# A change to a kernel

A Trainium2 kernel in raw Bass. Each change is traced through the code before it is run; then its result is given, and at the end why.

## The inputs

From the reference program:

~~~python
D_MODEL = 1024
BATCH = 1
SEQ = 512
DEPTH = 2
HEAD_DIM = 64
N_RET = 6
N_NSA = 6
N_KV = 2
HPG = N_NSA // N_KV
N_GM = 4
GM_DIM = 64
RET_W = N_RET * HEAD_DIM
NSA_W = N_NSA * HEAD_DIM
GM_W = N_GM * GM_DIM
MIX_W = RET_W + NSA_W + GM_W
RET_CHUNK = 128
CMP_LEN = 32
CMP_STRIDE = 16
SEL_BLOCK = 64
N_SEL = 16
WINDOW = 512
Q_BLOCK = 128
GM_CHUNK = 128
N_BUCKETS = 32
MAX_DISTANCE = 128
ROPE_THETA = 10000.0
D_FF = -(-8 * D_MODEL // (3 * 256)) * 256
SPLIT_SIZES = (RET_W, RET_W, RET_W, RET_W, NSA_W, 3 * 2 * N_KV * HEAD_DIM, 3 * N_NSA, 2 * GM_W)
IN_W = sum(SPLIT_SIZES)
EPS = 1e-6
BIG = 1e9
NEG = -1e30
GRID_W = 64
CTX_LEN = 256
N_MIXERS = 2
N_DN_LAYERS = (DEPTH + N_MIXERS - 1) // N_MIXERS
N_DA_LAYERS = DEPTH // N_MIXERS
DN_HEADS = 8
DN_DK = 128
DN_DV = 128
DN_CONV = 5
DN_CHUNK = 64
DA_HEADS = 8
DA_DIM = 64
DA_QBLOCK = 128
ROPE_BASE = 10000.0
FFN_HIDDEN = -(-(8 * D_MODEL) // (3 * 256)) * 256
DEEPNORM_ALPHA = (2.0 * DEPTH) ** 0.25
LN_EPS = 1e-5
def setup_inputs(seed=0):
    out = dict(first_inputs(seed))
    for name, value in second_inputs(seed + 1).items():
        if name != "x":
            out[name + "_2"] = value
    return out
def setup_inputs(seed=0):
    import zlib
    import numpy as np
    out = dict(_drawn_inputs(seed))
    spreads = {}
    factors = {'nsa_q_gain': 8.0,
     'nsa_k_gain': 8.0,
     'gm_b': 6.254,
     'ffn_norm': 2.891,
     'ada_b_2': 6.155,
     'dn_norm_g_2': 31.318,
     'da_lambda_2': 4.493,
     'da_subln_g_2': 30.404,
     'rel_bias': 2.91}
    for name, (base, spread) in spreads.items():
        noise = np.random.default_rng([zlib.crc32(name.encode()), seed]).standard_normal(out[name].shape)
        drawn = base * np.exp(spread * noise) if base else spread * noise
        out[name] = jnp.asarray(drawn.astype(out[name].dtype))
    for name, factor in factors.items():
        out[name] = (out[name] * factor).astype(out[name].dtype)
    return out
~~~

## The kernel

This version passes the check below. Parts that the changes do not touch are left out, as marked.

~~~python
import math
import numpy as np
import concourse.bass as bass
from concourse import mybir
from concourse.alu_op_type import AluOpType as ALU
F32 = mybir.dt.float32
F32R = mybir.dt.float32r
ACT = mybir.ActivationFunctionType
AX = mybir.AxisListType
P = 128
EPS = 1e-6
D = 1024
KT = D // P
SEQ = 512
CTX = 256
NT1 = SEQ // P
NT2 = (SEQ + CTX) // P
DEPTH = 2
HD = 64
# ... lines 20 to 24 left out
QUARTERS = 4
# ... lines 26 to 37 left out
HALF = 4
SM = {}
# ... lines 40 to 42 left out
    SM[_name] = (_at, _n)
# ... lines 44 to 53 left out
    out, at = {}, 0
# ... lines 55 to 72 left out
        self.tensor, self.at, self.end = tensor, start, end
    def take(self, *shape):
        n = int(np.prod(shape))
        start, self.at = self.at, self.at + n
# ... lines 77 to 90 left out
def cols(table, tile, name, *shape):
    at, n = table[name]
    v = tile[:, at:at + n]
    if len(shape) == 2:
        v = v.rearrange("p (a b) -> p a b", b=shape[1])
    return v
class Semaphores:
    def __init__(self, nc):
# ... lines 99 to 101 left out
        self.loaded = sem("loaded")
# ... lines 103 to 209 left out
        self.mods_loaded = sem("mods_loaded")
# ... lines 211 to 239 left out
def build(nc, T):
    k = Ctx()
    k.nc, k.T = nc, T
    k.later = []
    k.dve_piece = 0
    S = Semaphores(nc)
    k.S = S
# ... lines 247 to 259 left out
    with nc.sbuf_tensor("arena", [P, ARENA], F32) as arena:
# ... lines 261 to 265 left out
    k.ring, k.ring_lo, k.hi = [[v[:, PIECE * i:PIECE * (i + 1)] for i in range(n)]
                               for v, n in ((pieces_in, RING), (pieces_lo, RING), (pieces_hi, 2))]
# ... lines 268 to 271 left out
    k.value = lambda v: bass.AP(xt_mem, v.offset, v.ap)
# ... lines 273 to 279 left out
    k.ident = cols(C0, k.c0, "ident")
    k.ones = cols(C0, k.c0, "ones")
    k.small = common.take(256)
# ... lines 283 to 291 left out
    k.sm = lasting.take(N_SM)
# ... lines 293 to 304 left out
    k.eps = k.small[:, 255:256]
    k.both = lambda nt: (k.xTh, k.xTl) if nt > NT1 else (k.x1h, k.x1l)
# ... lines 307 to 340 left out
    with nc.Block() as block:
        @block.sync
        def _(sp):
            src = T["pieces"]
            for i in range(RING):
# ... lines 346 to 348 left out
                sp.dma_start(k.ring[i], src[i]).then_inc(S.full[i], 16)
            with sp.Fori(1, N_PIECES // RING) as turn:
                for i in range(RING):
                    sp.wait_ge(S.empty[i], 1)
                    sp.sem_clear(S.empty[i])
                    sp.dma_start(k.ring[i], src[bass.ds(turn * RING + i, 1)]
                                 .rearrange("a p n -> (a p) n")).then_inc(S.full[i], 16)
            for i in range(N_PIECES % RING):
                sp.wait_ge(S.empty[i], 1)
                sp.sem_clear(S.empty[i])
                sp.dma_start(k.ring[i], src[N_PIECES - N_PIECES % RING + i]).then_inc(S.full[i], 16)
        @block.tensor
        def _(pe):
            e = Chained(pe, S.pe_chain)
            for layer in range(DEPTH):
                k.layer = layer
# ... lines 365 to 367 left out
            second_pe(k, e, slot)
        @block.scalar
        def _(act):
            e = Chained(act, S.act_chain)
            setup_act(k, e)
            for layer in range(DEPTH):
                k.layer = layer
                if layer:
                    act.dma_start(k.sm, T["small1"][bass.ds(layer, 1)].rearrange("a p n -> (a p) n")).then_inc(S.loaded, 16)
                for stage_act, arg in ((in_t_act, None), (in_tok_act, None), (retention_act, None), (out_act, None), (ffn1_act, None)):
                    stage_act(k, e, arg)
                    stage_end(k, e, "act")
            second_act(k, e)
        @block.vector
        def _(dve):
            e = Chained(dve, S.dve_chain)
            setup_dve(k, e)
            for layer in range(DEPTH):
                k.layer = layer
# ... lines 387 to 392 left out
        def _(pool):
            e = Chained(pool, S.pool_chain)
            for _layer in range(DEPTH):
# ... lines 396 to 440 left out
def split_dve(k, e, n, with_lo=True):
    dve, S = e.eng, k.S
    i = k.dve_piece % RING
    k.dve_piece += 1
    if n >= 2:
        dve.wait_ge(S.piece_used, n - 1)
    dve.wait_ge(S.full[i], 16)
    dve.sem_clear(S.full[i])
    e.link(dve.tensor_copy(k.hi[n % 2], k.ring[i]))
    if with_lo:
        split_lo_dve(k, e, n, i)
    return i
# ... lines 453 to 484 left out
def setup_act(k, e):
    act, S, T = e.eng, k.S, k.T
# ... lines 487 to 490 left out
    act.dma_start(k.sm, T["small1"][0]).then_inc(S.loaded, 16)
# ... lines 492 to 505 left out
def setup_dve(k, e):
    dve, S = e.eng, k.S
    e.link(dve.memset(k.eps, EPS))
# ... lines 509 to 514 left out
    S = k.S
# ... lines 516 to 520 left out
    S = k.S
# ... lines 522 to 525 left out
    S = k.S
    act.wait_ge(S.line_ready, 2)
    act.dma_start(k.T["line"].rearrange("h (a b) -> h a b", b=512), k.line).then_inc(S.spilled, 16)
def hankel_act(k, act):
    S = k.S
    act.wait_ge(S.spilled, 16)
    for h in range(N_NSA):
        act.dma_start(k.hankel[:, h, :], bass.AP(k.T["line"].tensor, h * 1024, [[1, P], [1, 896]])).then_inc(S.hankel_loaded, 16)
# ... lines 534 to 536 left out
def flips_pe(k, pe, h):
    S = k.S
# ... lines 539 to 543 left out
    flip = cols(C1, k.c1, "flip")
    for i, (at, n) in enumerate(((0, 512), (512, 384))):
        last = pe.matmul(k.ps[:, flip_bank(h) + i, 0:n], flip, k.hankel[:, h, at:at + n], start=True, stop=True)
    last.then_inc(S.flip_ps, 1)
def flips_dve(k, dve, h):
    S = k.S
# ... lines 550 to 554 left out
        at = 415 - P * i
# ... lines 556 to 558 left out
    def __init__(self, nt, banks=(4, 5, 6, 7), groups=(range(KT),)):
# ... lines 560 to 566 left out
class TurnPe:
    def __init__(self, k, pe, src, turn, released, source=None, made=None, made_from=0):
        self.k, self.pe, self.src, self.turn, self.released, self.n = k, pe, src, turn, released, 0
        self.source, self.made, self.made_from = source, made, made_from
    def upto(self, count):
        ahead = len(self.turn.banks)
        while self.n < min(count, len(self.turn.jobs)):
# ... lines 574 to 580 left out
            for t in range(m):
                last = self.pe.transpose(self.turn.bank(self.k, self.n)[:, t * P:(t + 1) * P],
                                         self.src[:, t0 + t, kt * P:(kt + 1) * P], self.k.ident)
# ... lines 584 to 590 left out
def turn_scaled_act(k, e, dst, turn, scale=None, before={}):
    act, S = e.eng, k.S
    for n, kt, t0, span in turn.each():
        for step in before.get(n, ()):
            step()
        act.wait_ge(S.tr_done, n + 1)
        act.activation(dst[0][:, kt, span], turn.bank(k, n), ACT.Copy,
                       scale=scale(kt) if scale else 1.0).then_inc(S.x_hi_ready, 1)
def turn_scaled_dve(k, e, dst, turn, scale=None, halfway=None, before={}):
    dve, S = e.eng, k.S
    for n, kt, t0, span in turn.each():
        if halfway and n == len(turn.jobs) // 2:
            halfway()
        for step in before.get(n, ()):
            step()
        hi, lo = dst[0][:, kt, span].bitcast(F32), dst[1][:, kt, span]
        dve.wait_ge(S.x_hi_ready, n + 1)
        if scale:
            ins = dve.scalar_tensor_tensor(lo, turn.bank(k, n), scale(kt), hi, ALU.mult, ALU.subtract)
# ... lines 610 to 618 stand in the diff
def turn_shifted_dve(k, e, dst, turn, before={}):
    dve, S = e.eng, k.S
    def rest(n):
        _, kt, t0, span = turn.each()[n]
        lo = dst[1][:, kt, span]
        dve.wait_ge(S.x_hi_ready, n + 1)
        dve.tensor_tensor(lo, k.value(lo), dst[0][:, kt, span].bitcast(F32), ALU.subtract).then_inc(S.x_lo_ready, 1)
    for n, kt, t0, span in turn.each():
        for step in before.get(n, ()):
            step()
        dve.wait_ge(S.tr_taken_act, n + 1)
        dve.tensor_copy(dst[0][:, kt, span], k.value(dst[1][:, kt, span])).then_inc(S.x_hi_ready, 1)
# ... lines 631 to 634 left out
FFN1_TURN = Turn(NT1, banks=(5, 6, 7))
def squares_act(k, e, spare, added=None):
    act, S = e.eng, k.S
    act.activation(k.small[:, 254:255], k.eps, ACT.Sqrt)
# ... lines 639 to 645 left out
    act.activation(k.small[:, 12:16], k.small[:, 8:12], ACT.Sqrt).then_inc(S.std_ready, 1)
def squares_dve(k, e):
    dve, S = e.eng, k.S
    dve.wait_ge(S.squares_ready, NT1)
# ... lines 650 to 668 stand in the diff
    if k.layer == 0:
        bias_line_pe(k, pe)
    if k.layer:
        spin_pe(k, pe, k.bias[:, 0, :], 3, 2)
    pe.wait_ge(S.normed_ready, NT1)
    turn = TurnPe(k, pe, k.hn, IN_TURN, S.x_lo_ready)
    turn.upto(4)
    for g in range(13):
        if g % 2 == 0:
            w = take_split(k, pe, slot, g // 2)
        if k.layer == 0 and g in FLIPS_AT:
            for h in (g - 6, g - 5):
                flips_pe(k, pe, h)
        if k.layer == 0 and 2 <= g < 4:
            pe.wait_ge(S.line_ready, g - 1)
        if g == 12:
            if k.layer == 0:
# ... lines 686 to 704 left out
        at = NG_AT + 2 * NG * kt
# ... lines 706 to 714 left out
        last = pe.transpose(k.ps[:, 5, 2 * NG * t:2 * NG * (t + 1)], k.tmp[0:2 * NG, t * P:(t + 1) * P],
                            k.ident[0:2 * NG, 0:2 * NG])
    last.then_inc(k.S.ng_turned, 1)
def pair(v, *index):
    return tuple(part[(slice(None),) + index] for part in v)
def in_t_act(k, e, _):
    act, S = e.eng, k.S
# ... lines 722 to 728 stand in the diff
            act.wait_ge(S.ng_done, 1)
            act.activation(k.tmp[0:2 * NG, 0:512], k.ps[0:2 * NG, 4, :], ACT.Copy).then_inc(S.ng_copied, 1)
            act.wait_ge(S.ng_summed, 1)
            act.activation(k.gates[:, :, :], k.gates[:, :, :], ACT.Sigmoid).then_inc(S.gates_ready, 1)
# ... lines 733 to 736 left out
def in_t_dve(k, e, _):
    dve, S = e.eng, k.S
    first = FirstPiece(k, e)
    rms_dve(k, e, "attn_norm", IN_TURN, {0: [first.quarter], 4: [first.quarter]})
    first.rest()
    if k.layer == 0:
        bias_line_dve(k, dve)
    for n in range(1, 6):
        split_dve(k, e, n)
        if k.layer == 0 and n >= 4:
            flips_dve(k, dve, 2 * n - 8)
            flips_dve(k, dve, 2 * n - 7)
    piece = split_dve(k, e, 6, with_lo=False)
# ... lines 750 to 752 left out
    if k.layer == 0:
        flips_dve(k, dve, 4)
        flips_dve(k, dve, 5)
    dve.tensor_scalar(k.gains[:, 0:1], cols(SM, k.sm, "q_gain"), HD ** -0.5, None, ALU.mult)
    dve.tensor_copy(k.gains[:, 1:4], cols(SM, k.sm, "k_gain"))
    ws = cols(SM, k.sm, "ws", 4, P)
    mask = cols(C1, k.c1, "causal")
    dve.wait_ge(S.c1_loaded, 16 * (k.layer + 1))
# ... lines 761 to 766 left out
    for h in range(N_NSA):
        ins = dve.tensor_scalar(k.gates[:, 0, 3 * h:3 * h + 1], k.gates[:, 0, 3 * h:3 * h + 1],
                                cols(C1, k.c1, "valid"), None, ALU.mult)
# ... lines 770 to 773 left out
def in_tok_pe(k, e, slot):
    pe, S = e.eng, k.S
    nn = len(NORM_GROUPS)
    def statistics(n):
# ... lines 778 to 780 left out
        pe.matmul(k.ps[:, n % 4, :], cols(C1, k.c1, "blk"), k.tmpv(n), start=True, stop=True).then_inc(S.stat_done, 1)
# ... lines 782 to 802 left out
def in_tok_act(k, e, _):
    act, S = e.eng, k.S
# ... lines 805 to 812 left out
    for n in range(12):
        if n + 1 < nn:
            square(n + 1)
        if n < nn:
# ... lines 817 to 819 left out
            act.activation(k.stdv(n), k.ps[:, n % 4, :], ACT.Sqrt, bias=k.eps).then_inc(S.nstd_ready, 1)
# ... lines 821 to 825 left out
        elif c == 1:
            act.activation(out[:, 0:384], ps[:, 0:384], ACT.Silu)
# ... lines 828 to 830 left out
def in_tok_dve(k, e, _):
    dve, S = e.eng, k.S
# ... lines 833 to 840 left out
    def rotate(r):
# ... lines 842 to 844 left out
        e.link(dve.tensor_tensor(k.rstdv, k.tt[:, r, :], cols(C1, k.c1, "cos"), ALU.mult))
        e.link(dve.tensor_tensor(k.swapped[:, r, :], k.swapped[:, r, :], cols(C1, k.c1, "sin"), ALU.mult))
        e.link(dve.tensor_tensor(k.tt[:, r, :], k.rstdv, k.swapped[:, r, :], ALU.add))
    FirstPiece(k, e).rest()
    for n in range(N_POST):
        if n % 2 == 0 and n // 2 + 1 < 6:
            split_dve(k, e, n // 2 + 1)
# ... lines 852 to 856 left out
    S = k.S
# ... lines 858 to 872 left out
    S = k.S
# ... lines 874 to 880 left out
    S = k.S
# ... lines 882 to 887 left out
        last = pe.matmul(k.ps[0:N_CMP, 7, 64 + 64 * g:128 + 64 * g], k.hidc[0:64, 2 + g, 0:N_CMP], w2v[0:64, :],
                         start=True, stop=True)
# ... lines 890 to 895 left out
def compress_act(k, act):
    S = k.S
# ... lines 898 to 910 left out
    act.activation(k.kcstd[:, 0:N_CMP], k.ps[:, 7, 256:256 + N_CMP], ACT.Sqrt, bias=k.eps).then_inc(S.kn_std, 1)
def compress_inputs_dve(k, dve, e):
    S = k.S
# ... lines 914 to 931 left out
    S = k.S
# ... lines 933 to 955 left out
    pe, S = e.eng, k.S
# ... lines 957 to 1000 left out
    act, S = e.eng, k.S
# ... lines 1002 to 1010 left out
    dve, S = e.eng, k.S
# ... lines 1012 to 1057 left out
    pe, S = e.eng, k.S
# ... lines 1059 to 1105 left out
def nsa_act(k, e, _):
    act, S = e.eng, k.S
    for s in range(N_PAIRS + 2):
        if 1 <= s <= N_PAIRS:
            v = s - 1
            nk = pair_keys(v)
            for g in range(2):
# ... lines 1113 to 1115 left out
                act.activation(k.pexp(v, g)[:, 0:nk], k.sneg(v, g)[:, 0:nk], ACT.Exp,
                               bias=k.nmax[:, 2 * v + g:2 * v + g + 1], scale=-1.0).then_inc(S.p_ready, 1)
# ... lines 1118 to 1128 left out
    dve, S = e.eng, k.S
# ... lines 1130 to 1173 left out
    pool, S = e.eng, k.S
# ... lines 1175 to 1188 left out
def rows_pe(k, e, slot, xT, nt, chunks, turn=None):
    pe, S = e.eng, k.S
# ... lines 1191 to 1220 left out
ROWS_TURN = {nt: Turn(nt, groups=(range(0, 4), range(4, KT))) for nt in (NT1, NT2)}
def out_pe(k, e, slot):
    turn = TurnPe(k, e.eng, k.mix, ROWS_TURN[NT1], k.S.x_lo_ready, made=k.S.head_scaled, made_from=RET_AT // P)
# ... lines 1224 to 1228 left out
    S = k.S
    turn_scaled_act(k, e, (k.x1h, k.x1l), ROWS_TURN[NT1], before={3: [lambda: retention_root_act(k, e.eng)]})
    cond_act(k, e, _)
    squares_act(k, e, k.back_x[:, 0:D], S.mm_taken)
def out_dve(k, e, _):
    first = FirstPiece(k, e)
    turn_scaled_dve(k, e, (k.x1h, k.x1l), ROWS_TURN[NT1], halfway=lambda: split_dve(k, e, 1),
                    before={**{q: [first.quarter] for q in range(QUARTERS)}, 4: [lambda: retention_scaled_dve(k, e.eng, e)]})
# ... lines 1237 to 1241 left out
    dve, S = e.eng, k.S
# ... lines 1243 to 1248 left out
def ffn_pe(k, e, slot, xT, hs, nt, between=None, late=None, turn=None):
    pe, S = e.eng, k.S
# ... lines 1251 to 1259 left out
        last = product3(k, pe, k.ps[:, 4 * (1 - c) + t, :], pair(hs[j % len(hs)], slice(t * P, (t + 1) * P)),
                        pair(w, slice(512 * (f % 4), 512 * (f % 4) + 512)), f == 0, f == FT - 1)
# ... lines 1262 to 1300 left out
def ffn_act(k, e, silu, hid, hs, nt, between=None, late=None):
    act, S = e.eng, k.S
    for f in range(FT):
# ... lines 1304 to 1306 left out
        act.activation(silu[:, f % 2, 0:nt * P], k.ps[:, 2 * (f % 2), 0:nt * P], ACT.Silu).then_inc(S.silu_ready, 1)
# ... lines 1308 to 1324 left out
def ffn_dve(k, e, silu, hid, hs, nt, finish, between=None, late=None, turn=None, normed=False):
    dve, S = e.eng, k.S
# ... lines 1327 to 1344 left out
    for c in range(2):
        for f in range(FT):
# ... lines 1347 to 1350 left out
            if n < FT + 12:
                if f % 4 == 1 and n < FT + 11:
                    piece = split_dve(k, e, n, with_lo=False)
                if (f % 4 == 2 or f == FT - 1) and n < FT + 11:
                    split_lo_dve(k, e, n, piece)
            if c == 1 and f == FT - 1:
                split_dve(k, e, FT + 11)
# ... lines 1358 to 1366 left out
ADA_AT = tuple(range(21))
# ... lines 1368 to 1372 left out
def ada_load_act(k, act, n):
    S = k.S
    buffer = n % 2 if n < len(ADA_AT) else 0
    before = n - 2 if n < len(ADA_AT) else n - 1
    if before >= 0:
        act.wait_ge(S.ada_row0, before + 1)
        act.wait_ge(S.ada_row1, before + 1)
    act.dma_start(k.ada_raw[buffer], k.T["ada"][bass.ds(k.layer * ADA_PIECES + n, 1)].rearrange("a p n -> (a p) n")).then_inc(
        S.ada_here[buffer], 16)
def ada_add(k, eng, n, row, added):
    S = k.S
# ... lines 1384 to 1397 left out
    S = k.S
# ... lines 1399 to 1406 left out
    S = k.S
# ... lines 1408 to 1411 left out
        last = pe.transpose(k.ps[:, bank, P * blk:P * blk + P], k.ada_out[:, group, P * blk:P * blk + P], k.ident)
    last.then_inc(S.ada_tr, 1)
def ada_take_dve(k, dve, group):
    S = k.S
# ... lines 1416 to 1420 left out
    S = k.S
# ... lines 1422 to 1425 left out
def ffn1_pe(k, e, slot):
    pe, S = e.eng, k.S
# ... lines 1428 to 1441 left out
    turn = TurnPe(k, pe, k.hn, FFN1_TURN, S.x_lo_ready)
    turn.upto(3)
    ffn_pe(k, e, slot, k.both(NT1), k.hs_ring, NT1, between, late, turn)
    pe.wait_ge(S.mm_taken, NT1)
    spin_pe(k, pe, k.bias[:, 0, :], 6, 3)
def cond_act(k, e, _):
    act, S, T = e.eng, k.S, k.T
# ... lines 1449 to 1451 left out
    act.activation(k.cond, k.cond, ACT.Silu).then_inc(S.cond_ready, 1)
# ... lines 1453 to 1457 left out
def ffn1_act(k, e, _):
    act, S, T = e.eng, k.S, k.T
# ... lines 1460 to 1462 left out
    def late(j):
# ... lines 1464 to 1468 left out
        if j == FT + 4:
            act.wait_ge(S.ada_taken, 3)
            if k.layer == DEPTH - 1:
                act.dma_start(k.x[:, 4:6, :], T["ctx"].rearrange("(t p) d -> p t d", p=P)).then_inc(S.loaded, 16)
# ... lines 1473 to 1491 stand in the diff
    def between(f):
        if f in ADA_TAKEN_AT:
            ada_take_dve(k, dve, ADA_TAKEN_AT.index(f))
        if f in ADA_TURNED_AT:
# ... lines 1496 to 1508 left out
    ffn_dve(k, e, k.silu, k.hid, k.hs_ring, NT1, lambda n: add_dve(k, e, (n,), lambda n: (n + 4) % 8), between, late,
            lambda before: rms_dve(k, e, "ffn_norm", FFN1_TURN, before))
    squares_dve(k, e)
def place2(k, arena, arena_end, x_mem):
# ... lines 1513 to 1517 left out
    k.mod_all = lasting.take(DEPTH * 96)
    k.modcol = k.mod_all.rearrange("p (l w a b) -> p l w a b", l=DEPTH, w=6, b=2)
    k.rt = lasting.take(2, 512)
    k.c2 = lasting.take(N_C2)
# ... lines 1522 to 1525 left out
    k.dn = a.take(N_DN)
# ... lines 1527 to 1530 left out
    k.wab = k.hs[:, 1, 1, :].rearrange("p (k c) -> p k c", c=2 * N_WAB)
# ... lines 1532 to 1539 left out
    k.wab_raw = k.vT[2][:, 0:KT * N_WAB].rearrange("p (k c) -> p k c", c=N_WAB)
# ... lines 1541 to 1593 left out
FFN_TURN = {nt: Turn(nt) for nt in (NT1, NT2)}
def mod_scale(k, layer, which):
    return lambda kt, t0: k.modcol[:, layer, 3 * which + 1, kt, t0 // 4:t0 // 4 + 1]
def mod_shift(k, layer, which):
    return lambda kt, t0: k.modcol[:, layer, 3 * which, kt, t0 // 4:t0 // 4 + 1]
def modt_turn_pe(k, pe, nt, source=None):
    turn = TurnPe(k, pe, k.x, FFN_TURN[nt], k.S.tr_taken_act, source)
    turn.upto(4)
    return turn
def normed_turn_pe(k, pe, nt):
    def source(t0):
# ... lines 1605 to 1612 stand in the diff
def scales_raised_dve(k, dve, layer):
    scales = k.modcol[:, layer, 1:6:3, :, :].rearrange("p w a b -> p w (a b)")
    return dve.tensor_scalar(scales, scales, 1.0, None, ALU.add)
def norms_in_mods_dve(k, dve, e):
    S = k.S
    dve.wait_ge(S.mods_loaded, 16)
    e.link(scales_raised_dve(k, dve, 1))
    ln = cols(C2, k.c2, "ln").rearrange("p (n w a) -> p n w a", n=3, w=2)
    part = k.small[:, 224:224 + 2 * KT].rearrange("p (a b) -> p a b", b=2)
    for n, (layer, which) in enumerate(NORMED):
        shift, scale = k.modcol[:, layer, 3 * which, :, :], k.modcol[:, layer, 3 * which + 1, :, :]
        e.link(dve.tensor_tensor(part, scale, ln[:, n, 1, :].unsqueeze(2).broadcast_to([P, KT, 2]), ALU.mult))
        e.link(dve.tensor_tensor(shift, shift, part, ALU.add))
        e.link(dve.tensor_tensor(scale, scale, ln[:, n, 0, :].unsqueeze(2).broadcast_to([P, KT, 2]), ALU.mult))
def gate_rows_act(k, e, layer):
    mods = k.T["mods"]
    for n in range(4):
        c = (0, 6)[n // 2]
        row = (c // 4) * P + 32 * (c % 4) + n % 2
        e.eng.dma_start(k.gt[:, n, :].rearrange("p (b n) -> p b n", n=512),
                        bass.AP(mods.tensor, (layer * 2 * P + row) * 512, [[0, P], [32 * 512, 2], [1, 512]])).then_inc(k.S.gate_rows_loaded, 16)
def nothing_pe(k, e, slot, _):
    pass
def nothing(k, e, _):
# ... lines 1637 to 1650 stand in the diff
    return k.stat[:, i, :].rearrange("p (t c) -> p t c", c=8)
N_QKV = 3 * HALF
SEGS = ((0, 512, 0), (512, 256, 516))
def qkv_dst(k, n):
    return (k.qT[:, n, :] if n < 4 else k.kT[:, n - 4, :]) if n < 8 else k.vT[n % 4]
def head_columns_pe(k, pe, slot, n, segs, turn=None, between=None):
    S = k.S
# ... lines 1658 to 1661 left out
    for s, (at, m, _) in enumerate(segs):
# ... lines 1663 to 1675 left out
def gate_products_pe(k, pe):
    pe.wait_ge(k.S.hs_ready, 1)
    for s, (at, m, _) in enumerate(SEGS):
        for kt in range(KT):
            for part, x in enumerate((k.xTh, k.xTl)):
                last = pe.matmul(k.ps[0:2 * N_WAB, 6 + s, 0:m], k.wab[:, kt, :], x[:, kt, at:at + m],
# ... lines 1682 to 1686 left out
        last = pe.transpose(k.ps[:, 6, 2 * N_WAB * t:2 * N_WAB * (t + 1)], k.ab[0:2 * N_WAB, t * P:(t + 1) * P],
                            k.ident[0:2 * N_WAB, 0:2 * N_WAB])
    last.then_inc(k.S.ab_ps, 1)
def decay_sums_pe(k, pe):
    pe.wait_ge(k.S.log_decay_ready, 1)
    g = st_(k, G_)
    for d in range(2):
        pe.matmul(k.ps[:, 7, 24 * d:24 * d + 24], cols(C2, k.c2, "tri", 2, P)[:, d, :], g[:, :, 4 * d:4 * d + 4],
# ... lines 1695 to 1697 left out
    S = k.S
# ... lines 1699 to 1702 left out
        last = pe.matmul(qkv_sums(k, v)[:, t:t + 1], k.sqr[v % 2][:, t * P:(t + 1) * P], k.ones[:, 0:1],
                         start=True, stop=True)
    last.then_inc(S.stat_done, 1)
def head_turned_pe(k, pe, v):
    S = k.S
# ... lines 1708 to 1711 left out
        last = pe.transpose(k.ps[:, 6 + t // 4, (t % 4) * P:(t % 4) * P + P], qkv_dst(k, v)[:, t * P:(t + 1) * P], k.ident)
# ... lines 1713 to 1715 left out
def qkv_pe(k, e, slot, _):
    pe = e.eng
    turn = modt_turn_pe(k, pe, NT2) if k.half == 0 else None
    for n in range(N_QKV + 2):
        if n == N_QKV:
            pe.wait_ge(k.S.mm_taken, N_QKV - 1)
        if n < N_QKV:
# ... lines 1723 to 1731 left out
        if n == N_QKV + 1:
            spin_pe(k, pe, k.c2[:, 0:512], 0, 5)
        if n >= 6:
            head_turned_pe(k, pe, n - 2)
    spin_pe(k, pe, k.c2[:, 0:512], 0, 2)
# ... lines 1737 to 1749 left out
    S = k.S
# ... lines 1751 to 1755 left out
def decay_factors_act(k, act):
    S = k.S
    act.wait_ge(S.prefix_ready, 1)
    act.activation(k.stat[:, EPRE, :], k.stat[:, PRE, :], ACT.Exp)
    act.activation(k.stat[:, ETOT, :], k.stat[:, TOT, :], ACT.Exp)
    act.activation(k.stat[:, EKD, :], k.stat[:, TA, :], ACT.Exp).then_inc(S.exps_ready, 1)
def qkv_act(k, e, _):
    act, S = e.eng, k.S
    if k.half == 0:
        park_act(k, e)
    e.link(act.activation(k.small[:, 0:8], cols(DN, k.dn, "alog"), ACT.Exp))
    act.wait_ge(S.padding_ready, 2)
    taps = cols(DN, k.dn, "conv", 12, 5)
    for n in range(N_QKV + 2):
        if 1 <= n <= N_QKV:
            v = n - 1
            act.wait_ge(S.convolved, v + 1)
            for at, m, to in SEGS:
                last = act.activation(qkv_dst(k, v)[:, at:at + m], k.conv[v % 2][:, to:to + m], ACT.Silu)
            last.then_inc(S.qkv_silu, 1)
            if v < 8:
                act.wait_ge(S.qkv_silu, v + 1)
# ... lines 1778 to 1786 stand in the diff
                act.wait_ge(S.convolved, n - 1)
            for s, (at, m, to) in enumerate(SEGS):
                ps = k.ps[:, 2 * (n % 2) + s, 0:m]
                act.activation(k.raw[n % 2][:, to + 2:to + 2 + m], ps, ACT.Copy)
                last = act.activation(k.conv[n % 2][:, to:to + m], ps, ACT.Copy, scale=taps[:, n, 2:3])
# ... lines 1792 to 1801 left out
        if n >= 6:
            v = n - 2
            dst = k.kc_ if v < 8 else k.vc_
            act.wait_ge(S.tr_done, first_turns(k) + v - 3)
# ... lines 1806 to 1811 stand in the diff
    hi, lo = k.wab[:, :, 0:N_WAB], k.wab[:, :, N_WAB:2 * N_WAB]
    e.link(dve.tensor_copy(hi, k.wab_raw))
    dve.tensor_tensor(lo, k.wab_raw, hi.bitcast(F32), ALU.subtract).then_inc(k.S.hs_ready, 1)
def gate_inputs_dve(k, dve, e):
    S = k.S
# ... lines 1817 to 1820 left out
    dt = cols(DN, k.dn, "dt").unsqueeze(1).broadcast_to([P, NT2, 8])
# ... lines 1822 to 1825 left out
    S = k.S
# ... lines 1827 to 1832 left out
    S = k.S
# ... lines 1834 to 1838 left out
    S = k.S
# ... lines 1840 to 1854 left out
def qkv_dve(k, e, _):
    dve, S = e.eng, k.S
    first = FirstPiece(k, e)
    if k.half == 0:
        scales_raised_dve(k, dve, 0).then_inc(S.mods_ready, 1)
        modt_dve(k, e, NT2, {2 * q: [first.quarter] for q in range(QUARTERS)})
        dve.wait_ge(S.loaded, 16 * 3)
# ... lines 1862 to 1865 left out
        for at, end in ((0, 2), (514, 518), (774, 776)):
            dve.memset(k.raw[i][:, at:end], 0.0)
        dve.memset(k.conv[i][:, 512:516], 0.0).then_inc(S.padding_ready, 1)
    taps = cols(DN, k.dn, "conv", 12, 5)
    split_dve(k, e, 1)
    for n in range(N_QKV):
        if n % 2 == 0 and 2 <= n < N_QKV - 2:
            split_dve(k, e, n // 2 + 1)
# ... lines 1874 to 1911 left out
    at = {}
    for engine, ops in ORDERS.items():
        n = 0
        for turn in range(steps + 1):
# ... lines 1916 to 1926 left out
    place, last = {}, {}
    for n in sorted(PE_AT):
        name, s, d = PE_AT[n]
        ring = int(name in IN_BLOCKS)
# ... lines 1931 to 1935 left out
PLACE = rings()
class Steps:
# ... lines 1938 to 1940 left out
    def seen(self, name, s, d):
        if s < 0:
            return
        engine, n = AT[name, s, d]
        if self.known.get(engine, 0) < n:
# ... lines 1946 to 1979 left out
def scan_pe(k, e, slot, _):
# ... lines 1981 to 1984 left out
    def ready(s, d, name, needs):
        before = PLACE[name, s, d][1]
# ... lines 1987 to 2009 left out
    def of(d, name, a=None):
# ... lines 2011 to 2137 left out
def scan_act(k, e, _):
    act = e.eng
    st = Steps(k, act, "act")
    act.dma_start(k.dn, k.T["dn"][1:3][bass.ds(k.half, 1)].rearrange("a p n -> (a p) n")).then_inc(k.S.loaded, 16)
# ... lines 2142 to 2204 left out
    act.wait_ge(k.S.loaded, 16)
# ... lines 2206 to 2209 left out
def scan_dve(k, e, _):
# ... lines 2211 to 2253 left out
    def wya(s, d):
        if runs(s):
            plus = cols(C2, k.c2, "zero_eye", 2, 32).unsqueeze(2).broadcast_to([P, 2, HALF, 32])
# ... lines 2257 to 2279 left out
def scan_pool(k, e, _):
    pool = e.eng
    st = Steps(k, pool, "pool")
    imask = cols(C2, k.c2, "imask", 2, P)
    gmask = cols(C2, k.c2, "gmask", 2, P)
    e.link(pool.memset(k.oacc, 0.0))
    def tt(s, d, name, dst, a, b, op, *needs):
# ... lines 2287 to 2289 left out
        st.done(pool.tensor_tensor(dst, a, b, op))
# ... lines 2291 to 2299 left out
    def x1(s, d):
        tt(s, d, "x1", k.buf[d]["xc"], k.buf[d]["l1"][:, 0, :, :], cols(C2, k.c2, "eye").unsqueeze(1).broadcast_to([P, HALF, 64]),
# ... lines 2302 to 2317 left out
    act, S = e.eng, k.S
# ... lines 2319 to 2324 left out
def head_norm_dve(k, e, mix, nt, sq, gain, floors, split=()):
    dve, S = e.eng, k.S
# ... lines 2327 to 2334 left out
    for n in split:
        split_dve(k, e, n)
# ... lines 2337 to 2342 left out
def z_pe(k, e, slot, _):
    rows_pe(k, e, slot, k.both(NT2), NT2, 2)
def z_act(k, e, _):
    act, S, T = e.eng, k.S, k.T
    act.wait_ge(S.parked, 16)
    act.dma_start(k.omix.rearrange("p t (h n) -> p t h n", h=2), T["o_park"].rearrange("h p t n -> p t h n")).then_inc(S.loaded, 16)
    act.dma_start(k.x, T["x_park"]).then_inc(S.x_back, 16)
    gate_rows_act(k, e, 0)
    act.wait_ge(S.loaded, 16)
    head_norm_act(k, e, k.omix, NT2, k.osq2)
    for n in range(2 * NT2):
        c, t = divmod(n, NT2)
        act.wait_ge(S.mm_done, n + 1)
        act.activation(k.z[:, t, 512 * c:512 * c + 512], k.ps[:, n % 8, :], ACT.Silu).then_inc(S.mm_taken, 1)
    act.wait_ge(S.gate_rows_loaded, 64)
def z_dve(k, e, _):
    dve, S = e.eng, k.S
    FirstPiece(k, e).rest()
    split_dve(k, e, 1)
    head_norm_dve(k, e, k.omix, NT2, k.osq2, cols(C2, k.c2, "norm_g"),
# ... lines 2363 to 2368 left out
def proj_pe(k, e, slot, arg):
    src, nt = arg
    turn = TurnPe(k, e.eng, k.mixed[src], ROWS_TURN[nt], k.S.x_lo_ready, made=k.S.head_scaled if src == "a" else None)
    turn.upto(4)
    rows_pe(k, e, slot, k.both(nt), nt, 2, turn)
    e.eng.wait_ge(k.S.mm_taken, NT1 + 1)
    spin_pe(k, e.eng, k.c2[:, 0:512], 4 if nt > NT1 else 0, 5)
def subln_column(k, src):
    return (lambda kt: cols(C3, k.c3, "subln_column")) if src == "a" else None
def proj_act(k, e, arg):
    src, nt = arg
    turn_scaled_act(k, e, k.both(nt), ROWS_TURN[nt], subln_column(k, src))
    close_stats_act(k, e, nt)
def proj_dve(k, e, arg):
    src, nt = arg
    first = FirstPiece(k, e)
    before = {q: [first.quarter] for q in range(QUARTERS)}
    if src == "a":
        def scaled(h):
            def step():
                o = k.amix[:, :, P * h:P * h + P]
                rstd = k.small[:, 0:8 * NT1].rearrange("p (t h) -> p t h", h=8)[:, :, h]
                e.eng.tensor_tensor(o, o, rstd.unsqueeze(2).broadcast_to([P, NT1, P]), ALU.mult).then_inc(k.S.head_scaled, 1)
# ... lines 2392 to 2399 stand in the diff
def gated_add_dve(k, e, jobs, gate, t0, nt, bank_of):
    dve, S = e.eng, k.S
    for n in jobs:
        c, t = n // nt, t0 + n % nt
# ... lines 2404 to 2425 left out
    dve, S = e.eng, k.S
# ... lines 2427 to 2433 left out
    act, S = e.eng, k.S
    act.wait_ge(S.var_ready, 1)
    act.activation(k.small[:, 120:120 + nt], k.small[:, 112:112 + nt], ACT.Sqrt).then_inc(S.dev_ready, 1)
def normed_act(k, e, index, nt, rows):
    act, S = e.eng, k.S
    for t in range(0, nt, 2):
        act.activation(k.x[:, t, :], k.x[:, t, :], ACT.Identity, bias=k.small[:, 136 + t:137 + t],
                       scale=k.small[:, 128 + t:129 + t]).then_inc(S.centred, 1)
    act.dma_start(rows, k.T["ln"][index:index + 1].broadcast_to([P, 2, D])).then_inc(S.rows_loaded, 16)
def normed_dve(k, e, nt):
    dve, S = e.eng, k.S
# ... lines 2445 to 2448 left out
    pool, S = e.eng, k.S
# ... lines 2450 to 2454 left out
    S, x = k.S, k.x[:, t, :]
# ... lines 2456 to 2461 left out
def last_act(k, e):
    act, S = e.eng, k.S
    out = k.T["out"].rearrange("(t p) d -> p t d", p=P)
    act.activation(k.small[:, 254:255], k.eps, ACT.Sqrt)
# ... lines 2466 to 2471 left out
def last_dve(k, e, n):
    dve, S = e.eng, k.S
# ... lines 2474 to 2487 left out
    dve.wait_ge(S.loaded, 16)
# ... lines 2489 to 2493 left out
def ffn3_pe(k, e, slot, _):
    spin_pe(k, e.eng, k.c2[:, 0:512], 3, 2)
    ffn_pe(k, e, slot, k.both(NT1), k.hs_ring, NT1, turn=normed_turn_pe(k, e.eng, NT1))
def ffn3_act(k, e, _):
    normed_act(k, e, 2, NT1, k.lnrow_at[2])
    modt_act(k, e, 1, 1, NT1)
    e.eng.dma_start(k.last_rows, k.T["ln"][3:4].broadcast_to([P, 2, D])).then_inc(k.S.loaded, 16)
# ... lines 2501 to 2505 left out
def ffn3_dve(k, e, _):
    normed_dve(k, e, NT1)
    ffn_dve(k, e, k.silu2, k.hid2, k.hs_ring, NT1,
            lambda n: last_dve(k, e, n),
            turn=lambda before: modt_dve(k, e, NT1, before), normed=True)
# ... lines 2511 to 2521 left out
def ffn_all_pe(k, e, slot, _):
    pe, S = e.eng, k.S
    xT = k.both(NT2)
    spin_pe(k, pe, k.c2[:, 0:512], 3, 2)
    turn = normed_turn_pe(k, pe, NT2)
# ... lines 2527 to 2551 left out
        last = product3(k, pe, k.ps[:, bank, :],
                        pair(hs_whole(k, j), slice(t * P, (t + 1) * P)),
                        pair(w, slice(512 * i, 512 * i + 512)), f == 0, f == FT - 1)
# ... lines 2555 to 2573 left out
def ffn_all_act(k, e, _):
    act, S = e.eng, k.S
    normed_act(k, e, 0, NT2, k.lnrow_at[0])
    modt_act(k, e, 0, 1, NT2)
    for f in range(FT):
# ... lines 2579 to 2581 left out
        act.activation(k.hid_all[:, f, :], hid_bank(k, f, 0), ACT.Silu).then_inc(S.silu_ready, 1)
# ... lines 2583 to 2595 left out
    dve, S = e.eng, k.S
# ... lines 2597 to 2630 left out
    pe, S = e.eng, k.S
    spin_pe(k, pe, k.c2[:, 0:512], 3, 2)
    turn = normed_turn_pe(k, pe, NT2)
# ... lines 2634 to 2663 left out
def dap_act(k, e, _):
    act, S, T = e.eng, k.S, k.T
    normed_act(k, e, 1, NT2, k.lnrow_at[1])
    act.dma_start(k.c3, T["c3"]).then_inc(S.loaded, 16)
    modt_act(k, e, 1, 0, NT2)
    act.dma_start(k.rotary, T["rotary"]).then_inc(S.loaded, 16)
    act.dma_start(k.lamt[:, 0:128].rearrange("p (a b) -> p a b", b=64), T["lam"][0:1].broadcast_to([P, 2, 64])).then_inc(S.lam_loaded, 16)
    act.dma_start(k.rb.rearrange("p (a b) -> p a b", b=64)[:, 0:2, :], T["lam"][1:2].broadcast_to([P, 2, 64])).then_inc(S.lam_loaded, 16)
    for n in range(16):
# ... lines 2673 to 2675 left out
        ins = act.activation(da_dst(k, n)[:, 0:512], k.ps[:, 2 * (n % 2), :], ACT.Copy,
                             scale=-HD ** -0.5 if n < 8 else 1.0)
# ... lines 2678 to 2695 left out
def dap_dve(k, e, _):
    dve, S = e.eng, k.S
# ... lines 2698 to 2701 left out
    dve.wait_ge(S.loaded, 32)
# ... lines 2703 to 2727 left out
    pe, S = e.eng, k.S
# ... lines 2729 to 2735 left out
        for at, m, _ in SEGS:
# ... lines 2737 to 2775 left out
def da_act(k, e, _):
    act, S = e.eng, k.S
# ... lines 2778 to 2782 left out
        at = HALF_KEYS * part
        act.activation(k.apt[v % 2][:, at:at + HALF_KEYS], k.ps[:, 6, 0:HALF_KEYS], ACT.Copy).then_inc(S.pt_ready, 1)
    for u in range(n + 2):
        for c in range(2):
            if u >= 2 and c == 0:
                turned_half(u - 2, 0)
            if u < n:
# ... lines 2790 to 2792 left out
                act.activation(k.ap[u % 3][:, c, :], da_scores(k, u, c), ACT.Exp, bias=k.amin[:, 2 * u + c:2 * u + c + 1],
                               scale=-1.0, accum_out=k.asum[:, 2 * u + c:2 * u + c + 1]).then_inc(S.p_ready, 1)
# ... lines 2795 to 2800 left out
    dve, S = e.eng, k.S
    n = len(AUNITS)
    def lowest(u, c):
        at = 2 * u + c
# ... lines 2805 to 2840 left out
    pool, S = e.eng, k.S
# ... lines 2842 to 2923 left out
        at, n = C1[name]
# ... lines 2925 to 2959 left out
        at = SM["w2k"][0]
# ... lines 2961 to 3020 left out
def kernel(**inputs):
# ... lines 3022 to 3045 left out
    T = {}
    for name, a in arrays.items():
        arrays[name] = np.ascontiguousarray(a)
        T[name] = nc.dram_tensor(name, a.shape, F32, kind="ExternalInput").ap()
    T["out"] = nc.dram_tensor("out", (SEQ, D), F32, kind="ExternalOutput").ap()
    T["line"] = nc.dram_tensor("line", (N_NSA, 1024), F32).ap()
    T["mods"] = nc.dram_tensor("mods", (DEPTH, 2, P, 512), F32).ap()
    T["modcol"] = nc.dram_tensor("modcol", (DEPTH, P, 96), F32).ap()
    T["x_park"] = nc.dram_tensor("x_park", (P, NT2, D), F32).ap()
    T["o_park"] = nc.dram_tensor("o_park", (2, P, NT2, HALF * P), F32).ap()
# ... lines 3056 to 3058 left out
~~~

## The check

Each version is built for the chip and then run in the instruction-level simulator with its race detector on. The run must end, and the outputs must be finite and agree with the reference within bounds. A version can fail by a data race, a semaphore race, a deadlock, NaN or inf, wrong values, a read of memory that it has not written, or a refusal by the build. The simulator fills memory that was never written with NaN and refuses most reads of bytes that still belong to an earlier tile.

## Change 1, to the kernel above

~~~diff
--- before.py
+++ after.py
@@ -610,9 +610,11 @@
         else:
             ins = dve.tensor_tensor(lo, turn.bank(k, n), hi, ALU.subtract)
         ins.then_inc(S.x_lo_ready, 1)
-def turn_shifted_act(k, e, dst, turn, scale, shift):
+def turn_shifted_act(k, e, dst, turn, scale, shift, before={}):
     act, S = e.eng, k.S
     for n, kt, t0, span in turn.each():
+        for step in before.get(n, ()):
+            step()
         act.wait_ge(S.tr_done, n + 1)
         act.activation(k.value(dst[1][:, kt, span]), turn.bank(k, n), ACT.Identity, bias=shift(kt, t0),
                        scale=scale(kt, t0)).then_inc(S.tr_taken_act, 1)
@@ -650,19 +652,21 @@
     dve.tensor_scalar(k.small[:, 8:12], k.small[:, 0:4], 1.0 / D, EPS, ALU.mult, ALU.add).then_inc(S.meansq_ready, 1)
     dve.wait_ge(S.std_ready, 1)
     dve.reciprocal(k.small[:, 16:20], k.small[:, 12:16])
+def norm_gain(k, name):
+    return k.small[:, 240:248] if name == "attn_norm" and k.layer else cols(SM, k.sm, name)
 def rms_act(k, e, name, turn):
     act, S = e.eng, k.S
     for t in range(0, NT1, 2):
         act.activation(k.hn[:, t, :], k.x1[:, t, :], ACT.Copy, scale=k.small[:, 16 + t:17 + t]).then_inc(S.normed_ready, 1)
-    if name == "attn_norm":
+    if name == "attn_norm" and not k.layer:
         act.wait_ge(S.loaded, 16)
-    g = cols(SM, k.sm, name)
+    g = norm_gain(k, name)
     turn_scaled_act(k, e, (k.x1h, k.x1l), turn, lambda kt: g[:, kt:kt + 1])
 def rms_dve(k, e, name, turn, before={}):
     dve, S = e.eng, k.S
     for t in range(1, NT1, 2):
         dve.tensor_scalar(k.hn[:, t, :], k.x1[:, t, :], k.small[:, 16 + t:17 + t], None, ALU.mult).then_inc(S.normed_ready, 1)
-    g = cols(SM, k.sm, name)
+    g = norm_gain(k, name)
     turn_scaled_dve(k, e, (k.x1h, k.x1l), turn, lambda kt: g[:, kt:kt + 1], before=before)
 def in_t_pe(k, e, slot):
     pe, S = e.eng, k.S
@@ -722,7 +726,11 @@
     rms_act(k, e, "attn_norm", IN_TURN)
     if k.layer == 0:
         bias_line_act(k, act)
+    else:
+        act.dma_start(k.sm, k.T["small1"][k.layer]).then_inc(S.loaded, 16)
     for g in range(13):
+        if k.layer and g == 4:
+            act.wait_ge(S.loaded, 16)
         if k.layer == 0 and g == 4:
             hankel_act(k, act)
         if g == 12:
@@ -1473,19 +1481,20 @@
             else:
                 act.wait_ge(S.ada_ps, 3)
                 act.dma_start(k.c1[:, 0:2 * PIECE], T["c1"][:, 0:2 * PIECE]).then_inc(S.c1_loaded, 16)
+                at, n = SM["attn_norm"]
+                act.dma_start(k.small[:, 240:248], T["small1"][k.layer + 1][:, at:at + n]).then_inc(S.loaded, 16)
             act.dma_start(T["mods"][bass.ds(k.layer, 1)].rearrange("a g p n -> (a p) g n"), k.ada_out[:, 1:3, :]).then_inc(S.ada_stored, 16)
         if j == FT + 19:
             act.wait_ge(S.ada_tr_taken, 3)
             act.dma_start(T["modcol"][bass.ds(k.layer, 1)].rearrange("a p n -> (a p) n"), k.ada_cols).then_inc(S.ada_stored, 16)
+    rms_act(k, e, "ffn_norm", FFN1_TURN)
     act.dma_start(k.ada_bias, T["ada_b"][bass.ds(k.layer, 1)].rearrange("a p g n -> (a p) g n")).then_inc(S.ada_b_loaded, 16)
     ada_load_act(k, act, 0)
     if k.layer == DEPTH - 1:
         act.dma_start(k.mod_all[:, 0:96], T["modcol"][0]).then_inc(S.loaded, 16)
-    rms_act(k, e, "ffn_norm", FFN1_TURN)
     ffn_act(k, e, k.silu, k.hid, k.hs_ring, NT1, between, late)
     squares_act(k, e, k.silu.rearrange("p a b -> p (a b)"), S.mm_taken)
-    if k.layer == DEPTH - 1:
-        act.wait_ge(S.loaded, 32)
+    act.wait_ge(S.loaded, 32 if k.layer == DEPTH - 1 else 16)
     act.wait_ge(S.ada_stored, 32)
 def ffn1_dve(k, e, _):
     dve = e.eng
@@ -1605,8 +1614,8 @@
         pe.wait_ge(k.S.centred, t0 // 4 + 2)
         pe.wait_ge(k.S.centred_dve, t0 // 4 + 2)
     return modt_turn_pe(k, pe, nt, source)
-def modt_act(k, e, layer, which, nt):
-    turn_shifted_act(k, e, k.both(nt), FFN_TURN[nt], mod_scale(k, layer, which), mod_shift(k, layer, which))
+def modt_act(k, e, layer, which, nt, before={}):
+    turn_shifted_act(k, e, k.both(nt), FFN_TURN[nt], mod_scale(k, layer, which), mod_shift(k, layer, which), before)
 def modt_dve(k, e, nt, before={}):
     turn_shifted_dve(k, e, k.both(nt), FFN_TURN[nt], before)
 NORMED = ((0, 1), (1, 0), (1, 1))
@@ -1637,14 +1646,15 @@
     pass
 def park_act(k, e):
     act, S, T = e.eng, k.S, k.T
-    act.dma_start(k.mod_all[:, 96:192], T["modcol"][1]).then_inc(S.mods_loaded, 16)
-    act.dma_start(k.c2, T["c2"]).then_inc(S.loaded, 16)
-    act.dma_start(k.dn, T["dn"][0]).then_inc(S.loaded, 16)
-    act.dma_start(k.wab_raw, T["wab"]).then_inc(S.loaded, 16)
+    def constants():
+        act.dma_start(k.wab_raw, T["wab"]).then_inc(S.loaded, 16)
+        act.dma_start(k.c2, T["c2"]).then_inc(S.loaded, 16)
+        act.dma_start(k.dn, T["dn"][0]).then_inc(S.loaded, 16)
+        act.dma_start(k.mod_all[:, 96:192], T["modcol"][1]).then_inc(S.mods_loaded, 16)
     act.dma_start(T["x_park"], k.x).then_inc(S.x_parked, 16)
     act.sem_inc(S.parked, 16)
     act.wait_ge(S.mods_ready, 1)
-    modt_act(k, e, 0, 0, NT2)
+    modt_act(k, e, 0, 0, NT2, before={4: [constants]})
     act.wait_ge(S.loaded, 48)
 G_, BETA, PRE, TOT, EPRE, ETOT, NBE, EKD, NBETA, TA, TB, TC = range(12)
 def st_(k, i):
@@ -1778,9 +1788,6 @@
                 if v >= 2:
                     act.wait_ge(S.stat_done, v - 1)
                 act.activation(k.sqr[v % 2], qkv_dst(k, v), ACT.Square).then_inc(S.sq_ready, 1)
-        if n == 11:
-            decay_factors_act(k, act)
-            act.activation(k.small[:, 254:255], k.eps, ACT.Silu)
         if n < N_QKV:
             act.wait_ge(S.mm_done, n + 1)
             if n >= 2:
@@ -1806,6 +1813,8 @@
             act.activation(dst[:, 0:4, v % 4, :], k.ps[:, 6, :].rearrange("p (t c) -> p t c", c=P), ACT.Copy)
             act.activation(dst[:, 4:6, v % 4, :], k.ps[:, 7, 0:256].rearrange("p (t c) -> p t c", c=P),
                            ACT.Copy).then_inc(S.tr_taken_act, 1)
+        if n == N_QKV:
+            decay_factors_act(k, act)
     act.wait_ge(S.parked, 16)
     act.sem_clear(S.parked)
 def gate_weights_dve(k, dve, e):
@@ -2392,8 +2401,10 @@
             return step
         before = {0: [scaled(0), scaled(1), first.quarter], 1: [scaled(2), first.quarter], 2: [scaled(3), first.quarter],
                   3: [scaled(4), scaled(5), scaled(6), scaled(7), first.quarter]}
-    turn_scaled_dve(k, e, k.both(nt), ROWS_TURN[nt], subln_column(k, src), halfway=lambda: split_dve(k, e, 1), before=before)
-    for n in range(2, 4):
+    whole = nt > NT1
+    turn_scaled_dve(k, e, k.both(nt), ROWS_TURN[nt], subln_column(k, src),
+                    halfway=None if whole else lambda: split_dve(k, e, 1), before=before)
+    for n in range(1 if whole else 2, 4):
         split_dve(k, e, n)
     e.eng.wait_ge(k.S.x_back, 16)
     gated_add_dve(k, e, range(2 * nt), 0, 0, nt, lambda n: n % 8)
~~~

### Trace

1. The hunks in diff order.
- `turn_shifted_act` gains `before`, run ahead of the wait on `S.tr_done`.
- `norm_gain` picks `k.small[:, 240:248]` for `attn_norm` in layer 1. `rms_act` skips `wait_ge(S.loaded, 16)` in layer 1.
- `in_t_act`, layer 1: a DMA of `small1[1]` into `k.sm`, `S.loaded` +16, after `rms_act`; a wait for 16 at `g == 4`.
- `ffn1_act`: layer 0's `late` loads 8 columns into `k.small[:, 240:248]`, `S.loaded` +16. `rms_act` moves before the `ada_bias` and `ada_load_act` DMAs. The stage end waits for `S.loaded` 16 or 32.
- `modt_act` passes `before` on.
- `park_act`: the four constant loads move into job 4 of the turn and are reordered.
- `qkv_act`: `decay_factors_act` moves from the top of n = 11 to the end of n = 12, and a dummy Silu goes.
- `proj_dve`: for nt = 6, `split_dve(1)` comes after the turn.

2. `before` in `turn_shifted_act`. With the default `{}`, `before.get(n, ())` is empty and the order is as before. The other callers (`ffn3_act`, `ffn_all_act`, `dap_act`) pass nothing through `modt_act`, so they are untouched.

3. The gain columns. Who writes `k.small[:, 240:248]` before layer 1 reads it? In layer 0's `late`, the `else` branch issues the DMA from `small1[0 + 1]`, and the new last wait on `S.loaded` is `act.wait_ge(S.loaded, 32 if k.layer == DEPTH - 1 else 16)`, which is 16 in layer 0. One DMA of 16 in that stage meets it fully, provided that `S.loaded` begins the stage at 0. DVE reads the columns after the stage end, whose body is left out. The printed uses of `k.small` are 0:20, 112 and up, 128:142, 224:240, 254 and 255. None covers 240:248. A use in left-out lines cannot be checked.

4. Layer 1's load of `k.sm`. Was an earlier load removed in its place? The first hunk begins at line 610 in both files, so nothing above line 610 changes. The act block is above it and still says:
`if layer: act.dma_start(k.sm, T["small1"][bass.ds(layer, 1)]...).then_inc(S.loaded, 16)`.
So in layer 1 the whole of `k.sm` is loaded there, call it DMA A. Then `in_t_act` runs `rms_act` and issues `act.dma_start(k.sm, k.T["small1"][k.layer]).then_inc(S.loaded, 16)`, DMA B, to the same bytes.

5. Does anything order A before B? In the old code `rms_act` took `act.wait_ge(S.loaded, 16)` in both layers. The new condition `and not k.layer` drops it in layer 1. Between A and B, ACT executes:
- the Copy activations for t = 0 and 2, raising `normed_ready`;
- the scaled turn, first, middle and last jobs alike: wait `S.tr_done` n + 1, activate, increment `x_hi_ready`.

`tr_done` comes from PE transposes of `k.hn`. PE waits on `normed_ready` and `x_lo_ready`, and DVE waits on `x_hi_ready`. None of these printed waits is on `S.loaded`. A DVE wait on `c1_loaded` is a different semaphore and belongs to a DMA of the previous layer. So no printed chain carries A's completion to the issue of B.

6. Could the shared ACT queue order them? The Trainium skill's DMA page says that two DMAs through the same engine are not ordered and that only the completion semaphore orders them. Issue order therefore does not close this. Both writes carry the same values, so the numbers would agree, but they are two unordered writes of the same SBUF bytes.

7. The semaphore in that stage. From a start at 0, A gives 16 and B gives 16, so 32 in all. The wait at `g == 4` asks for 16. It can be met by A alone, by B alone, or by a mixture of engine increments from both; the DMA page warns of exactly this mixture for two DMAs sharing one semaphore. So passing the wait does not say that B has landed, and later readers such as `cols(SM, k.sm, "q_gain")` may overlap B's write. The same surplus of 16 may also arrive around the stage end, where clears presumably happen; that code is left out. This is a semaphore fault too, but it is met after B is issued.

8. `ffn1_act` order. Does moving `rms_act` ahead of the ada loads block PE or DVE? The ACT and DVE FFN1 turns come before the ffn loops that call `between`; on PE `turn.upto(3)` needs `normed_ready`, and the turn needs no ada data. Layer 1's stage ends at 32 from the ctx load and the modcol load, as before. No cycle is visible.

9. `park_act`. Job 4 runs `constants` after four activations, without waiting for DVE's results in the turn. DVE's `dve.wait_ge(S.loaded, 16 * 3)` follows `modt_dve`, whose ACT side issues all three loads at job 4 of 12 or more, so it is met. `wait_ge(S.loaded, 48)` still counts wab, c2 and dn. `mods_loaded` keeps its own semaphore, and its printed consumer waits for 16.

10. `qkv_act`. `decay_factors_act` waits on `prefix_ready` and now follows the n = 12 evacuation of v = 10. Whether DVE waits on `exps_ready` before `convolved` 12 is in left-out lines and cannot be decided here. The removed Silu only wrote column 254, a scratch column with no printed reader.

11. `proj_dve`, nt = 6. Pieces 1, 2 and 3 are still split in order: `range(1 if whole else 2, 4)` gives 1, 2, 3. A deadlock would need PE to want piece 1 before finishing its transposes; `rows_pe` is left out, so this stays open.

12. Weighing. The fault certain from printed lines is the retained load in the act block beside the new one in `in_t_act`, with the wait between them gone. The first thing met is the unordered pair of writes to `k.sm` at the start of layer 1; the ambiguous `wait_ge(S.loaded, 16)` comes four groups later. The places left open in steps 10 and 11 come later in the run. The forecast is a data race, with a semaphore race as the nearest alternative.

Verdict before the run: it fails with a data race (chance of passing: 7 in 100).

### Result

The version failed with a data race.

~~~text
RaceCondition: Single-core race (core 0)
WRITE(arena) without proper synchronization with prior op WRITE(arena) that updates loaded to 16, but this WRITE only waited on loaded >= 0 since its last clear or decrement (32 increments before that are not counted). Both are SDMA packets (numbered per (queue, engine) ring, over the whole run, in the order their producers registered them): prior is packets on HWDGE queue of Activation (qActDynamicHW) engines 0,1,2,3,4,5,6,7,8,9,10,11,12,13,14,15 (#49 on engine 0); current is packets on HWDGE queue of Activation (qActDynamicHW) engines 0,1,2,3,4,5,6,7,8,9,10,11,12,13,14,15 (#50 on engine 0):  [cut]
Prior Instruction I-23247 : ACT DMACopy out=[dt.float32@arena_set+19160:[[24512, 128], [1, 920]]] in=[dt.float32@small1_set+117760:[[920, 128], [1, 920]]] queue=qActDynamicHW mode=Copy oob_is_err=True cce_op=AluOpType.bypass single_packet=False ant_dge_precooked=True  update:S[loaded]+=16
Current Instruction I-23266 : ACT DMACopy out=[dt.float32@arena_set+19160:[[24512, 128], [1, 920]]] in=[dt.float32@small1_set+117760:[[920, 128], [1, 920]]] queue=qActDynamicHW mode=Copy oob_is_err=True cce_op=AluOpType.bypass single_packet=False ant_dge_precooked=True  update:S[loaded]+=16
~~~

## Trying a fix

Steps 4 to 6 found this: prior I-23247 is the act block's load of `k.sm`, current I-23266 the one in `in_t_act`, packets #49 and #50 on engine 0, with only `loaded >= 0` waited. One load must remain; the later one serves the change.

~~~diff
--- before.py
+++ after.py
@@ -373,6 +373,4 @@
             for layer in range(DEPTH):
                 k.layer = layer
-                if layer:
-                    act.dma_start(k.sm, T["small1"][bass.ds(layer, 1)].rearrange("a p n -> (a p) n")).then_inc(S.loaded, 16)
                 for stage_act, arg in ((in_t_act, None), (in_tok_act, None), (retention_act, None), (out_act, None), (ffn1_act, None)):
                     stage_act(k, e, arg)
~~~

With the act block's load gone, layer 1 loads `k.sm` once, and the wait for 16 at `g == 4` counts exactly that DMA, so step 7's surplus disappears too. DVE's read of `q_gain` then needs a chain from ACT's wait through bank reuse and `piece_used`, likely in left-out lines. The moved `decay_factors_act` and the later split of piece 1 remain possible hidden faults; the pass is more likely than not. Chance of passing: 77 in 100.

The patched version passed the check.

The passing run bears out the cause and shows none of the hidden faults that the forecast named. The patch cures the fault: the earlier of the two writes is gone, no order is added and no part of the change is lost; in layer 1 `k.sm` is now loaded only after `rms_act`. The chain to DVE's `q_gain` read was a guess at left-out lines. The hunks of the change were run only together, and the patched version was not run on a chip.

## Why change 1 failed

The deciding rule is the Trainium skill's DMA page: a shared queue does not order two DMAs; a wait on the first one's completion semaphore before the second is issued does. Before the change, layer 1 had one such load, and the `rms_act` wait `act.wait_ge(S.loaded, 16)` covered it.

On a chip the reported pair writes identical bytes, so that overlap alone should leave the right values. With two DMAs in flight on one semaphore, though, the page warns that a wait for 16 can pass on mixed increments before either has fully landed, leaving some partitions with layer 0's values. Whether that would occur is not run.

The trace in hindsight. The forecast before the run was right. Steps 4 to 6 decided it: the load retained above line 610, the dropped wait, and no order from the queue.

Step 3's list of the printed uses of `k.small` is incomplete where it stops at "0:20": `proj_dve` reads `k.small[:, 0:8 * NT1]`, which is 0:32. That still misses 240:248, so its conclusion stands. Step 1 is also wrong to put the old `decay_factors_act` at the top of n = 11: it stood after the `if 1 <= n <= N_QKV` block, before `act.wait_ge(S.mm_done, n + 1)`. Nothing in the verdict rests on it.

Step 7's second fault, 32 increments against a wait for 16, is absent from the patched version, where only the load in `in_t_act` remains before that wait.

Steps 3, 7, 10 and 11 left points open on unprinted lines. The passing run found no fault there under the checker; it settles nothing about the chip.

To carry over. When a change adds a DMA load at a new place and narrows the wait that covered the old one, check that the old load is gone, or that its full completion count is still awaited before the new load is issued. Otherwise two writes of the same bytes stand on one queue, which does not order them, and both feed one semaphore.
